# A change to a kernel

A Trainium2 kernel in Tile. Each change is traced through the code before it is run; then its result is given, and at the end why.

## The inputs

From the reference program:

~~~python
D_MODEL = 2048
BATCH = 1
SEQ = 2048
DEPTH = 1
D_MIX = D_MODEL
W_POOL = D_MIX // 2
W_LRU = D_MIX - W_POOL
POOL_WINDOWS = (2, 4, 8, 16)
N_POOL_GROUPS = len(POOL_WINDOWS)
POOL_GROUP = W_POOL // N_POOL_GROUPS
N_LRU_HEADS = 4
LRU_HEAD = W_LRU // N_LRU_HEADS
N_DIR = 2
CONV_WIDTH = 4
LRU_C = 8.0
EPS = 1e-6
kernel_name = "bidir_hybrid_pool_rglru_block"
_first_inputs = setup_inputs
_narrow_inputs = setup_inputs
~~~

The reference program's inputs, by name, type and shape:

~~~text
x: float32 [1, 2048, 2048]
c: float32 [1, 2048]
norm_g: float32 [1, 2048]
w_ada: float32 [1, 2048, 6144]
b_ada: float32 [1, 6144]
w_in: float32 [1, 2048, 4096]
b_in: float32 [1, 4096]
w_pool: float32 [1, 4, 256, 256]
b_pool: float32 [1, 4, 256]
pool_scale: float32 [1, 1024]
conv_w: float32 [1, 4, 1024]
conv_b: float32 [1, 1024]
w_gate: float32 [1, 2, 4, 256, 512]
b_gate: float32 [1, 2, 4, 512]
lru_lambda: float32 [1, 2, 1024]
out_norm_pool_g: float32 [1, 1024]
out_norm_lru_g: float32 [1, 1024]
w_out: float32 [1, 2048, 2048]
b_out: float32 [1, 2048]
final_norm_g: float32 [2048]
~~~

## The kernel

This version passes the check below.

~~~python
from collections import defaultdict
from contextlib import ExitStack
import concourse.bass as bass
import concourse.tile as tile
from concourse import mybir
from concourse._compat import with_exitstack
F32 = mybir.dt.float32
F32R = mybir.dt.float32r
AF = mybir.ActivationFunctionType
ALU = mybir.AluOpType
D = 2048
S = 2048
EPS = 1e-6
TB = 512
PAD = 8
WINDOWS = (2, 4, 8, 16)
GROUPS = [("L", 0), ("P", 3), ("L", 1), ("L", 2), ("P", 2), ("L", 3), ("P", 1), ("P", 0)]
PAIRS = [1, 4, 6, 7, 0, 2, 3, 5]
_sizes = [("norm_g", 16), ("b_ada", 48), ("b_in", 32), ("b_pool", 8), ("pool_scale", 8), ("conv_w", 32),
          ("conv_b", 8), ("b_gate", 32), ("lam", 16), ("gn_pool", 8), ("gn_lru", 8)]
VO = {}
_o = 0
for _n, _m in _sizes:
    VO[_n] = _o
    _o += _m
NV = _o
EO = {}
_o = 128
for _w in WINDOWS:
    EO[_w] = _o
    _o += _w - 1
NC = _o
@with_exitstack
def layer(ctx: ExitStack, tc: tile.TileContext, xc, xn, c, wada, win, wgate, wpool, wout, vecs, consts, bout, fng, out):
    nc = tc.nc
    pool = lambda name, bufs, **kw: ctx.enter_context(tc.tile_pool(name=name, bufs=bufs, **kw))
    one = pool("one", 1)
    s_p = pool("s", 8)
    m_p = pool("m", 3)
    raw_p = pool("raw", 7)
    big_p = pool("big", 8)
    tmp_p = pool("tmp", 10)
    gw_p = pool("gw", 1)
    uch_p = pool("uch", 1)
    dram = pool("dram", 1, space=bass.MemoryType.DRAM)
    ps_m = pool("ps_m", 5, space=bass.MemoryType.PSUM)
    ps_x = pool("ps_x", 3, space=bass.MemoryType.PSUM)
    def raw(name):
        return raw_p.tile([128, 2, TB], F32, tag="raw", name=name)
    def tmp(name):
        return tmp_p.tile([128, TB + 16], F32, tag="tmp", name=name)
    def big(name):
        return big_p.tile([128, S + 2 * PAD], F32, tag="big", name=name)
    def pm():
        return ps_m.tile([128, TB], F32, tag="pm", name="pm")
    def px():
        return ps_x.tile([128, TB], F32, tag="px", name="px")
    load = nc.sync.dma_start
    store = nc.sync.dma_start
    act = nc.scalar.activation
    vtt = nc.vector.tensor_tensor
    stt = nc.vector.scalar_tensor_tensor
    ptt = nc.gpsimd.tensor_tensor
    vec = one.tile([128, NV], F32, name="vec")
    cst = one.tile([128, NC], F32, name="cst")
    ones = one.tile([128, 128], F32, name="ones")
    epsc = one.tile([128, 1], F32, name="epsc")
    mod = one.tile([128, 48], F32, name="mod")
    sc = one.tile([128, 16], F32, name="sc")
    shv = one.tile([128, 16], F32, name="shv")
    gcol = one.tile([128, 16], F32, name="gcol")
    bias = one.tile([128, 8, 4], F32, name="bias")
    sp8 = one.tile([128, 16], F32, name="sp8")
    sp4 = one.tile([128, 16], F32, name="sp4")
    pbias = one.tile([128, 8], F32, name="pbias")
    carry = one.tile([128, 2, 2], F32, name="carry")
    ssq = one.tile([128, 16, 4], F32, name="ssq")
    rst = one.tile([128, 16], F32, name="rst")
    def V(name, i, n=1):
        return vec[:, VO[name] + i:VO[name] + i + n]
    gscr = [[dram.tile([128, 2, TB], F32, name=f"gs{g}_{t}") for t in range(4)] for g in range(8)]
    hscr = [[dram.tile([128, 2, TB], F32, name=f"hs{g}_{t}") for t in range(4)] for g in range(4)]
    yscr = [[dram.tile([128, 2, TB], F32, name=f"ys{g}_{t}") for t in range(4)] for g in range(8)]
    rscr = [dram.tile([128, TB], F32, name=f"rs{t}") for t in range(4)]
    bg = defaultdict(list)
    def at(t, fn, *a):
        bg[t].append((fn, a))
    NT1 = 256
    NT = 384
    def where1(t):
        g, i = divmod(t, 32)
        if g == 0 and i < 16:
            return 0, i % 2, i // 2
        return g, i // 8, i % 8
    def where2(t):
        i = t - NT1
        return i // 32, i // 8 % 4, i % 8
    S_t = {}
    M_t = {}
    xraw = {}
    wraw = {}
    yraw = {}
    xacc = {}
    def m_load(t):
        if t >= NT:
            return
        r = raw("xr")
        if t < NT1:
            g, tb, p = where1(t)
            load(out=r, in_=xc[tb, p])
        else:
            tb, dc, p = where2(t)
            load(out=r, in_=wout[p, dc])
        xraw[t] = r
    def m_split(t):
        if t >= NT:
            return
        r = xraw.pop(t)
        m = m_p.tile([128, 2, 2, TB], F32R, tag="m", name="m")
        mf = m.bitcast(F32)
        act(out=m[:, 0], in_=r, func=AF.Copy)
        vtt(out=m[:, 1], in0=r, in1=mf[:, 0], op=ALU.subtract)
        M_t[t] = m
        if t < 32:
            g, tb, p = where1(t)
            if tb % 2 == 0 and p == 0:
                xacc["t"] = big("xacc")
            a = xacc["t"][:, tb % 2 * 1024:tb % 2 * 1024 + 1024].rearrange("p (j t) -> p j t", j=2)
            if p == 0:
                act(out=a, in_=r, func=AF.Square)
            else:
                act(out=r, in_=r, func=AF.Square)
                ptt(out=a, in0=a, in1=r, op=ALU.add)
            if p == 7:
                ptt(out=a[:, 0], in0=a[:, 0], in1=a[:, 1], op=ALU.add)
                xacc[tb] = a[:, 0]
    def w_load(g, p):
        r = raw("wr")
        load(out=r, in_=win[g, p])
        wraw[g, p] = r
    cacc = {}
    def c_acc(g, p, r):
        if p == 0:
            cacc[g] = tmp("cacc")
        a = cacc[g][:, :TB]
        for j in range(2):
            k = 2 * p + j
            if k == 0:
                nc.vector.tensor_scalar(out=a, in0=r[:, j], scalar1=shv[:, 0:1], scalar2=None, op0=ALU.mult)
            else:
                stt(out=a, in0=r[:, j], scalar=shv[:, k:k + 1], in1=a, op0=ALU.mult, op1=ALU.add)
    def c_fin(g):
        a = cacc.pop(g)
        ps = px()
        for n in range(4):
            nc.tensor.matmul(out=ps[:, n:n + 1], lhsT=a[:, n * 128:(n + 1) * 128], rhs=ones[:, 0:1], start=True, stop=True)
        vtt(out=bias[:, g], in0=ps[:, 0:4], in1=V("b_in", 4 * g, 4), op=ALU.add)
    def w_split(g, p, with_c):
        r = wraw.pop((g, p))
        s = s_p.tile([128, 2, 2, TB], F32R, tag="s", name="s")
        sf = s.bitcast(F32)
        for j in range(2):
            k = 2 * p + j
            act(out=s[:, 0, j], in_=r[:, j], func=AF.Copy, scale=sc[:, k:k + 1])
            stt(out=s[:, 1, j], in0=r[:, j], scalar=sc[:, k:k + 1], in1=sf[:, 0, j], op0=ALU.mult, op1=ALU.subtract)
        if with_c:
            c_acc(g, p, r)
        S_t[g, p] = s
    def y_load(tb, p):
        r = raw("yr")
        load(out=r, in_=yscr[PAIRS[p]][tb])
        yraw[tb, p] = r
    def y_split(tb, p):
        r = yraw.pop((tb, p))
        s = s_p.tile([128, 2, 2, TB], F32R, tag="s", name="s")
        sf = s.bitcast(F32)
        rn = sq[GROUPS[PAIRS[p]][0]][:, tb * TB:(tb + 1) * TB]
        for j in range(2):
            vtt(out=r[:, j], in0=r[:, j], in1=rn, op=ALU.mult)
        act(out=s[:, 0], in_=r, func=AF.Copy)
        vtt(out=s[:, 1], in0=r, in1=sf[:, 0], op=ALU.subtract)
        S_t[8 + tb, p] = s
    def mm3(ps, a, asl, b, j, first, last, jb=None):
        nc.tensor.matmul(out=ps, lhsT=a[:, 0, j, asl], rhs=b[:, 0, j], start=first, stop=False)
        nc.tensor.matmul(out=ps, lhsT=a[:, 0, j, asl], rhs=b[:, 1, j], start=False, stop=False)
        nc.tensor.matmul(out=ps, lhsT=a[:, 1, j, asl], rhs=b[:, 0, j], start=False, stop=last)
    ada_t = {}
    cact = {}
    def make_cact():
        t = big("cact")[:, :D]
        load(out=t, in_=c.broadcast_to([128, D]))
        cact["t"] = t
    def cact_silu():
        act(out=cact["t"], in_=cact["t"], func=AF.Silu)
    def ada_load(i):
        t = big("ada")[:, :D]
        load(out=t, in_=wada[i])
        ada_t[i] = t
    def ada_dot(i):
        t = ada_t.pop(i)
        nc.vector.tensor_tensor_reduce(out=t, in0=t, in1=cact["t"], op0=ALU.mult, op1=ALU.add, scale=1.0, scalar=0.0,
                                       accum_out=mod[:, i:i + 1])
    def scale_fin(p):
        sl = slice(2 * p, 2 * p + 2)
        v = sc[:, sl]
        vtt(out=v, in0=mod[:, 16 + 2 * p:18 + 2 * p], in1=V("b_ada", 16 + 2 * p, 2), op=ALU.add)
        stt(out=v, in0=v, scalar=1.0, in1=V("norm_g", 2 * p, 2), op0=ALU.add, op1=ALU.mult)
    def shift_fin(i):
        vtt(out=shv[:, i:i + 1], in0=mod[:, i:i + 1], in1=V("b_ada", i), op=ALU.add)
    def rms_chain(src, n, dst):
        ps = px()
        nc.tensor.matmul(out=ps, lhsT=ones, rhs=src, start=True, stop=True)
        act(out=dst, in_=ps, func=AF.Sqrt, scale=1.0 / n, bias=epsc)
        nc.vector.reciprocal(out=dst, in_=dst)
    R_t = {}
    def x_rms(tb):
        r = tmp("rx")
        rms_chain(xacc.pop(tb), D, r[:, :TB])
        store(out=rscr[tb], in_=r[:, :TB])
        R_t[tb] = r
    def r_load(tb):
        r = tmp("rl")
        load(out=r[:, :TB], in_=rscr[tb])
        R_t[tb] = r
    u_t = {}
    g_t = {}
    sq = {}
    def u_alloc(g):
        u_t[g] = []
        for i in range(2):
            u = big(f"u{i}")
            nc.gpsimd.memset(u[:, 0:PAD], 0.0)
            nc.gpsimd.memset(u[:, PAD + S:], 0.0)
            u_t[g].append(u)
    def usl(tb):
        return slice(PAD + tb * TB, PAD + (tb + 1) * TB)
    def evac_raw(g, tb, banks):
        if g not in u_t:
            u_alloc(g)
        gr = raw("gr")
        for n, ps in enumerate(banks):
            dst = u_t[g][n][:, usl(tb)] if n < 2 else gr[:, n - 2]
            if n % 2 == 0:
                act(out=dst, in_=ps, func=AF.Copy)
            else:
                nc.vector.tensor_copy(dst, ps)
        g_t[g, tb] = gr
    def evac_fix(g, tb):
        r = R_t.pop(tb)[:, :TB]
        gr = g_t.pop((g, tb))
        for n in range(4):
            dst = u_t[g][n][:, usl(tb)] if n < 2 else gr[:, n - 2]
            ptt(out=dst, in0=dst, in1=r, op=ALU.mult)
        store(out=gscr[g][tb], in_=gr)
    def evac(g, tb, banks):
        if g not in u_t:
            u_alloc(g)
        r = R_t.pop(tb)[:, :TB]
        gr = raw("gr")
        for n, ps in enumerate(banks):
            dst = u_t[g][n][:, usl(tb)] if n < 2 else gr[:, n - 2]
            vtt(out=dst, in0=ps, in1=r, op=ALU.mult)
        store(out=gscr[g][tb], in_=gr)
    def add_bias(g, tb):
        for i in range(2):
            v = u_t[g][i][:, usl(tb)]
            act(out=v, in_=v, func=AF.Identity, bias=bias[:, g, i:i + 1])
    gw = {}
    gwr = {}
    def gw_load(h, d):
        gwr["r"] = raw("gwr")
        load(out=gwr["r"], in_=wgate[h, d])
    def gw_split():
        r = gwr.pop("r")
        w = gw_p.tile([128, 2, 2, TB], F32R, tag="gw", name="gw")
        act(out=w[:, 0], in_=r, func=AF.Copy)
        vtt(out=w[:, 1], in0=r, in1=w.bitcast(F32)[:, 0], op=ALU.subtract)
        gw["t"] = w
    def sq_alloc(kind):
        t = big("sq" + kind)[:, :S]
        nc.gpsimd.memset(t, 0.0)
        sq[kind] = t
    def lru_unit(g, h, d, tb, b, last):
        U = u_t[g]
        us = slice(PAD - 2 + tb * TB, PAD - 2 + (tb + 1) * TB)
        st = {}
        def conv():
            for i in range(2):
                q = 2 * h + i
                a = tmp("cv")[:, :TB]
                for k in range(4):
                    src = U[i][:, PAD - 2 + k + tb * TB:PAD - 2 + k + (tb + 1) * TB]
                    cw = V("conv_w", 8 * k + q)
                    if k == 0:
                        nc.vector.tensor_scalar(out=a, in0=src, scalar1=cw, scalar2=V("conv_b", q), op0=ALU.mult, op1=ALU.add)
                    else:
                        stt(out=a if k < 3 else U[i][:, us], in0=src, scalar=cw, in1=a, op0=ALU.mult, op1=ALU.add)
        def split():
            st["x"] = x = uch_p.tile([128, 2, 2, TB], F32R, tag="uch", name="uch")
            for i in range(2):
                act(out=x[:, 0, i], in_=U[i][:, us], func=AF.Copy)
                vtt(out=x[:, 1, i], in0=U[i][:, us], in1=x.bitcast(F32)[:, 0, i], op=ALU.subtract)
        def gates(i):
            for w in range(2):
                ps = px()
                m = 2 * w + i
                for j in range(2):
                    mm3(ps, gw["t"], slice(m * 128, (m + 1) * 128), st["x"], j, j == 0, j == 1)
                st["ps", w, i] = ps
        def sig(i):
            for w in range(2):
                v = tmp("ri"[w] + "g")[:, :TB]
                act(out=v, in_=st.pop(("ps", w, i)), func=AF.Sigmoid, bias=V("b_gate", (d * 4 + h) * 4 + 2 * w + i))
                st["ri"[w], i] = v
            ptt(out=st["i", i], in0=st["i", i], in1=U[i][:, us], op=ALU.mult)
        def expo():
            for i in range(2):
                q = d * 8 + 2 * h + i
                t = tmp("th")[:, :TB]
                act(out=t, in_=st["r", i], func=AF.Tanh, scale=sp4[:, q:q + 1])
                st["t", i] = t
            for i in range(2):
                q = d * 8 + 2 * h + i
                act(out=st["r", i], in_=st["r", i], func=AF.Exp, scale=sp8[:, q:q + 1])
        def scan():
            for i in range(2):
                act(out=st["t", i], in_=st["t", i], func=AF.Sqrt)
            if d == 0:
                st["h"] = raw("hf")
            for i in range(2):
                a, t, bx = st["r", i], st["t", i], st["i", i]
                stt(out=t, in0=a, scalar=1.0, in1=t, op0=ALU.add, op1=ALU.mult)
                vtt(out=bx, in0=bx, in1=t, op=ALU.mult)
                first = tb == (0 if d == 0 else 3)
                init = 0.0 if first else carry[:, d, i:i + 1]
                if d == 0:
                    o = st["h"][:, i]
                    nc.vector.tensor_tensor_scan(out=o, data0=a, data1=bx, initial=init, op0=ALU.mult, op1=ALU.add)
                    end = o[:, TB - 1:TB]
                else:
                    o = t
                    nc.vector.tensor_tensor_scan(out=o[:, ::-1], data0=a[:, ::-1], data1=bx[:, ::-1], initial=init,
                                                 op0=ALU.mult, op1=ALU.add)
                    end = o[:, 0:1]
                if tb != (3 if d == 0 else 0):
                    nc.vector.tensor_copy(carry[:, d, i:i + 1], end)
            if d == 0:
                store(out=hscr[h][tb], in_=st["h"])
        def reload():
            st["hf"] = raw("hl")
            load(out=st["hf"], in_=hscr[h][tb])
            st["g"] = raw("gl")
            load(out=st["g"], in_=gscr[g][tb])
        def merge():
            hf, gr = st["hf"], st["g"]
            for i in range(2):
                ptt(out=hf[:, i], in0=hf[:, i], in1=st["t", i], op=ALU.add)
                act(out=gr[:, i], in_=gr[:, i], func=AF.Silu, bias=bias[:, g, 2 + i:3 + i])
            for i in range(2):
                stt(out=gr[:, i], in0=hf[:, i], scalar=V("gn_lru", 2 * h + i), in1=gr[:, i], op0=ALU.mult, op1=ALU.mult)
                act(out=hf[:, i], in_=hf[:, i], func=AF.Square)
                v = sq["L"][:, tb * TB:(tb + 1) * TB]
                ptt(out=v, in0=v, in1=hf[:, i], op=ALU.add)
            store(out=yscr[g][tb], in_=gr)
            if last:
                del u_t[g]
        if d == 0:
            at(b, conv)
        at(b, split)
        at(b + 1, gates, 0)
        at(b + 2, sig, 0)
        at(b + 2, gates, 1)
        at(b + 3, sig, 1)
        at(b + 3, expo)
        at(b + 4, scan)
        if d == 1:
            at(b + 3, reload)
            at(b + 5, merge)
    def pool_unit(g, q, tb, b, last):
        w = WINDOWS[q]
        lo = w // 2
        hi = w - lo - 1
        st = {}
        def sums():
            if tb == 0:
                r = raw("pwr")
                load(out=r[:, :, :256], in_=wpool[q])
                pw = raw_p.tile([128, 2, 2, 256], F32R, tag="raw", name="pw")
                act(out=pw[:, 0], in_=r[:, :, :256], func=AF.Copy)
                vtt(out=pw[:, 1], in0=r[:, :, :256], in1=pw.bitcast(F32)[:, 0], op=ALU.subtract)
                gw["p"] = pw
            U = u_t[g]
            st["x"] = x = uch_p.tile([128, 2, 2, TB], F32R, tag="uch", name="uch")
            for i in range(2):
                t = tmp("pt")
                n = TB + w - 2
                o = PAD + tb * TB - lo
                eng = vtt
                eng(out=t[:, :n], in0=U[i][:, o:o + n], in1=U[i][:, o + 1:o + 1 + n], op=ALU.add)
                k = 2
                while k < w:
                    n -= k
                    eng(out=t[:, :n], in0=t[:, :n], in1=t[:, k:k + n], op=ALU.add)
                    k *= 2
                t = t[:, :TB]
                if tb == 0:
                    vtt(out=t[:, :lo], in0=t[:, :lo], in1=cst[:, EO[w]:EO[w] + lo], op=ALU.mult)
                if tb == 3 and hi:
                    vtt(out=t[:, TB - hi:], in0=t[:, TB - hi:], in1=cst[:, EO[w] + lo:EO[w] + lo + hi], op=ALU.mult)
                stt(out=t, in0=t, scalar=1.0 / w, in1=U[i][:, usl(tb)], op0=ALU.mult, op1=ALU.subtract)
                act(out=x[:, 0, i], in_=t, func=AF.Copy)
                vtt(out=x[:, 1, i], in0=t, in1=x.bitcast(F32)[:, 0, i], op=ALU.subtract)
            if last:
                del u_t[g]
        def mix():
            for m in range(2):
                ps = px()
                for j in range(2):
                    mm3(ps, gw["p"], slice(m * 128, (m + 1) * 128), st["x"], j, j == 0, j == 1)
                st["ps", m] = ps
            st["g"] = raw("gl")
            load(out=st["g"], in_=gscr[g][tb])
        def fin():
            gr = st["g"]
            for m in range(2):
                c_ = 2 * q + m
                y = tmp("py")[:, :TB]
                act(out=y, in_=st.pop(("ps", m)), func=AF.Identity, scale=V("pool_scale", c_), bias=pbias[:, c_:c_ + 1])
                st["y", m] = y
            for m in range(2):
                act(out=gr[:, m], in_=gr[:, m], func=AF.Silu, bias=bias[:, g, 2 + m:3 + m])
            for m in range(2):
                y = st["y", m]
                stt(out=gr[:, m], in0=y, scalar=V("gn_pool", 2 * q + m), in1=gr[:, m], op0=ALU.mult, op1=ALU.mult)
                act(out=y, in_=y, func=AF.Square)
                v = sq["P"][:, tb * TB:(tb + 1) * TB]
                ptt(out=v, in0=v, in1=y, op=ALU.add)
            store(out=yscr[g][tb], in_=gr)
        at(b, sums)
        at(b + 1, mix)
        at(b + 2, fin)
    def softplus():
        t = tmp("sp")
        lam = V("lam", 0, 16)
        e, s, s2, q = (t[:, 16 * i:16 * i + 16] for i in range(4))
        act(out=e, in_=lam, func=AF.Abs)
        act(out=e, in_=e, func=AF.Exp, scale=-1.0)
        nc.vector.tensor_scalar(out=s, in0=e, scalar1=2.0, scalar2=None, op0=ALU.add)
        nc.vector.reciprocal(out=s, in_=s)
        vtt(out=s, in0=s, in1=e, op=ALU.mult)
        vtt(out=s2, in0=s, in1=s, op=ALU.mult)
        nc.vector.tensor_scalar(out=q, in0=s2, scalar1=2.0 / 17, scalar2=2.0 / 15, op0=ALU.mult, op1=ALU.add)
        for k in (13, 11, 9, 7, 5, 3, 1):
            vtt(out=q, in0=q, in1=s2, op=ALU.mult)
            nc.vector.tensor_scalar(out=q, in0=q, scalar1=2.0 / k, scalar2=None, op0=ALU.add)
        vtt(out=q, in0=q, in1=s, op=ALU.mult)
        nc.vector.tensor_scalar(out=e, in0=lam, scalar1=-1.0, scalar2=0.0, op0=ALU.mult, op1=ALU.max)
        vtt(out=q, in0=q, in1=e, op=ALU.add)
        nc.vector.tensor_scalar(out=sp8, in0=q, scalar1=-8.0, scalar2=None, op0=ALU.mult)
        nc.vector.tensor_scalar(out=sp4, in0=q, scalar1=4.0, scalar2=None, op0=ALU.mult)
        vtt(out=pbias, in0=V("b_pool", 0, 8), in1=V("pool_scale", 0, 8), op=ALU.mult)
    o_t = {}
    fin = {}
    def o_load(tb, t):
        o = big("o")[:, :D]
        load(out=o, in_=xn[(4 * tb + t) * 128:(4 * tb + t + 1) * 128])
        o_t[tb, t] = o
    def o_add(tb, t):
        o = o_t[tb, t]
        ptt(out=o, in0=o, in1=fin["gb"], op=ALU.add)
    def rows_load():
        fin["gb"] = gw_p.tile([128, D], F32, tag="gw", name="gb")
        load(out=fin["gb"], in_=bout.broadcast_to([128, D]))
        fin["fg"] = uch_p.tile([128, D], F32, tag="uch", name="fg")
        load(out=fin["fg"], in_=fng.broadcast_to([128, D]))
    def gate_rows(i):
        if i == 0:
            fin["gate"] = big("gate")[:, :D]
        t = tmp("dg")
        for j in range(4):
            k = 4 * i + j
            nc.vector.tensor_scalar(out=t[:, j * 128:(j + 1) * 128], in0=cst[:, 0:128], scalar1=gcol[:, k:k + 1], scalar2=None,
                                    op0=ALU.mult)
        ps = px()
        nc.tensor.matmul(out=ps, lhsT=ones, rhs=t[:, :TB], start=True, stop=True)
        nc.vector.tensor_copy(fin["gate"][:, i * TB:(i + 1) * TB], ps)
        if i == 3:
            ptt(out=fin["gb"], in0=fin["gb"], in1=fin["gate"], op=ALU.mult)
    def out_evac(tb, dc, banks):
        ds = slice(dc * TB, (dc + 1) * TB)
        for t, ps in enumerate(banks):
            v = tmp("ov")[:, :TB]
            o = o_t[tb, t]
            vtt(out=v, in0=ps, in1=fin["gate"][:, ds], op=ALU.mult)
            vtt(out=o[:, ds], in0=o[:, ds], in1=v, op=ALU.add)
            act(out=v, in_=o[:, ds], func=AF.Square, accum_out=ssq[:, 4 * tb + t, dc:dc + 1])
    def out_row(tb, t):
        i = 4 * tb + t
        o = o_t.pop((tb, t))
        s = ssq[:, i]
        r = rst[:, i:i + 1]
        vtt(out=s[:, 0:2], in0=s[:, 0:2], in1=s[:, 2:4], op=ALU.add)
        vtt(out=r, in0=s[:, 0:1], in1=s[:, 1:2], op=ALU.add)
        act(out=r, in_=r, func=AF.Sqrt, scale=1.0 / D, bias=epsc)
        nc.vector.reciprocal(out=r, in_=r)
        stt(out=o, in0=o, scalar=r, in1=fin["fg"], op0=ALU.mult, op1=ALU.mult)
        store(out=out[i * 128:(i + 1) * 128], in_=o)
    LA = 5
    for i in range(16):
        at(12 + i, ada_load, i)
        at(16 + i, ada_dot, i)
        at(16 + i, shift_fin, i)
    at(20, softplus)
    at(15, x_rms, 0)
    at(16, evac_fix, 0, 0)
    at(16, x_rms, 1)
    at(17, evac_fix, 0, 1)
    at(22, x_rms, 2)
    at(30, x_rms, 3)
    def c_again(g, p):
        c_acc(g, p, wraw.pop((g, p)))
    for g, b in ((0, 33), (1, 42)):
        for p in range(8):
            at(b + p - 3, w_load, g, p)
            at(b + p, c_again, g, p)
        at(b + 8, c_fin, g)
    for tb in range(4):
        at(42, add_bias, 0, tb)
        at(max(52, 32 + 8 * tb + 8), add_bias, 1, tb)
    for g in range(2, 8):
        at(32 * g, c_fin, g)
        for tb in range(4):
            at(32 * g + 8 * tb + 8, add_bias, g, tb)
    for g in range(1, 8):
        for tb in range(4):
            at(32 * g + 8 * tb + 4, r_load, tb)
    at(98, make_cact)
    at(102, cact_silu)
    for i in range(16):
        at(102 + 2 * i, ada_load, 32 + i)
        at(103 + 2 * i, ada_dot, 32 + i)
    def gate_fin():
        vtt(out=gcol, in0=mod[:, 32:48], in1=V("b_ada", 32, 16), op=ALU.add)
    at(134, gate_fin)
    L_START = {0: (43, 68), 2: (98, 123), 3: (149, 174), 5: (200, 225)}
    at(68, sq_alloc, "L")
    at(70, sq_alloc, "P")
    for g, (f, r) in L_START.items():
        h = GROUPS[g][1]
        at(f - 3, gw_load, h, 0)
        at(f, gw_split)
        at(r - 3, gw_load, h, 1)
        at(r, gw_split)
    P_START = {1: (71, 77, 83, 89), 4: (164, 170, 177, 183), 6: (209, 221, 228, 234), 7: (240, 246, 250, 256)}
    units = []
    for g, (f, r) in L_START.items():
        for i in range(4):
            units.append((f + 6 * i, "L", g, 0, i, False))
            units.append((r + 6 * i, "L", g, 1, 3 - i, i == 3))
    for g, bs in P_START.items():
        for tb, b in enumerate(bs):
            units.append((b, "P", g, 0, tb, tb == 3))
    for tb in range(4):
        for i in range(4):
            at(NT1 + 32 * tb + 3 + i, o_load, tb, i)
            at(NT1 + 32 * tb + 4 + i, o_add, tb, i)
    def start_unit(u):
        b, kind, g, d, tb, last = u
        if kind == "L":
            lru_unit(g, GROUPS[g][1], d, tb, b, last)
        else:
            pool_unit(g, GROUPS[g][1], tb, b, last)
    rn_at = [(246, 0, "P"), (250, 0, "L")] + [(256 + 2 * tb + k, tb, kind) for tb in (1, 2, 3) for k, kind in enumerate("PL")]
    def rn(tb, kind):
        v = sq[kind][:, tb * TB:(tb + 1) * TB]
        rms_chain(v, S // 2, v)
    for t, tb, kind in rn_at:
        at(t, rn, tb, kind)
    at(258, rows_load)
    for i in range(4):
        at(258 + i // 2, gate_rows, i)
    nc.gpsimd.memset(ones, 1.0)
    nc.gpsimd.memset(epsc, EPS)
    make_cact()
    load(out=vec, in_=vecs)
    ada_load(16)
    ada_load(17)
    w_load(0, 0)
    m_load(0)
    m_load(1)
    ada_load(18)
    ada_load(19)
    load(out=cst, in_=consts)
    cact_silu()
    def s_step(p):
        ada_dot(16 + 2 * p)
        ada_dot(17 + 2 * p)
        scale_fin(p)
        w_split(0, p, False)
    s_step(0)
    m_split(0)
    m_split(1)
    banks = {}
    for t in range(NT):
        if t < 16:
            if t % 2 == 0:
                p = t // 2
                if p + 1 < 8:
                    w_load(0, p + 1)
                m_load(t + 2)
                m_load(t + 3)
                if p + 2 < 8:
                    ada_load(16 + 2 * p + 4)
                    ada_load(16 + 2 * p + 5)
            if t >= 14:
                m_load(t + 4)
        else:
            m_load(t + 4)
        if t < NT1:
            g, tb, p = where1(t)
            key = (g, tb)
            sk = g
            if t >= 24 and t % 32 >= 24 and g < 7:
                w_load(g + 1, p)
        else:
            tb, dc, p = where2(t)
            key = (8 + tb, dc)
            sk = 8 + tb
        if t < 14:
            if t % 2 == 0:
                s_step(t // 2 + 1)
        m_split(t + 2)
        if 25 <= t < NT1 and (t - 25) % 32 < 8 and (t - 25) // 32 < 7:
            w_split((t - 25) // 32 + 1, (t - 25) % 32, t >= 57)
        if t >= 249 and (t - 249) % 32 < 8 and (t - 249) // 32 < 4:
            y_load((t - 249) // 32, (t - 249) % 32)
            y_split((t - 249) // 32, (t - 249) % 32)
        if p == 0:
            if t == 0:
                banks[key] = [px(), px(), px(), pm()]
            else:
                banks[key] = [px(), px(), px(), pm()] if t >= NT1 and dc % 2 else [pm() for _ in range(4)]
        bk = banks[key]
        s, m = S_t[sk, p], M_t.pop(t)
        for n in range(4):
            for j in range(2):
                mm3(bk[n], s, slice(n * 128, (n + 1) * 128), m, j, p == 0 and j == 0, p == 7 and j == 1)
        if t >= NT1 and dc == 3 or t < NT1 and tb == 3:
            del S_t[sk, p]
        if p == 7:
            del banks[key]
            if t < 16:
                evac_raw(g, tb, bk)
            elif t < NT1:
                evac(g, tb, bk)
            else:
                out_evac(tb, dc, bk)
                if dc == 3:
                    for i in range(4):
                        out_row(tb, i)
        for u in units:
            if u[0] == t:
                start_unit(u)
        for fn, a in bg.pop(t, ()):
            fn(*a)
_INS = ["xc", "xn", "c", "wada", "win", "wgate", "wpool", "wout", "vecs", "consts", "bout", "fng"]
def _lay_out(x, c, norm_g, w_ada, b_ada, w_in, b_in, w_pool, b_pool, pool_scale, conv_w, conv_b, w_gate, b_gate,
             lru_lambda, out_norm_pool_g, out_norm_lru_g, w_out, b_out, final_norm_g):
    import numpy as np
    a = {}
    a["xn"] = x[0]
    a["xc"] = x[0].reshape(4, TB, 8, 2, 128).transpose(0, 2, 4, 3, 1)
    a["c"] = c
    a["wada"] = w_ada[0].T.reshape(48, 128, D)
    cols = []
    for kind, i in GROUPS:
        u = 1024 + 256 * i if kind == "L" else 256 * i
        cols += [slice(u, u + 256), slice(2048 + u, 2048 + u + 256)]
    w = np.concatenate([w_in[0][:, s] for s in cols], axis=1)
    a["win"] = w.reshape(8, 2, 128, 8, 512).transpose(3, 0, 2, 1, 4)
    bi = np.concatenate([b_in[0][s] for s in cols])
    a["wgate"] = w_gate[0].reshape(2, 4, 2, 128, 512).transpose(1, 0, 3, 2, 4)
    a["wpool"] = w_pool[0].reshape(4, 2, 128, 256).transpose(0, 2, 1, 3)
    rows = []
    for g in PAIRS:
        kind, i = GROUPS[g]
        r = 1024 + 256 * i if kind == "L" else 256 * i
        rows.append(w_out[0][r:r + 256].reshape(2, 128, 4, 512).transpose(2, 1, 0, 3))
    a["wout"] = np.stack(rows)
    parts = {"norm_g": norm_g, "b_ada": b_ada, "b_in": bi, "b_pool": b_pool, "pool_scale": pool_scale, "conv_w": conv_w,
             "conv_b": conv_b, "b_gate": b_gate, "lam": lru_lambda, "gn_pool": out_norm_pool_g, "gn_lru": out_norm_lru_g}
    a["vecs"] = np.concatenate([parts[n].reshape(m, 128).T for n, m in _sizes], axis=1)
    k = np.zeros((128, NC), np.float32)
    k[:, :128] = np.eye(128, dtype=np.float32)
    for w_ in WINDOWS:
        lo = w_ // 2
        hi = w_ - lo - 1
        for t in range(lo):
            k[:, EO[w_] + t] = w_ / (t + hi + 1)
        for t in range(hi):
            k[:, EO[w_] + lo + t] = w_ / (lo + hi - t)
    a["consts"] = k
    a["bout"] = b_out
    a["fng"] = final_norm_g.reshape(1, D)
    return {n: np.ascontiguousarray(v) for n, v in a.items()}
def kernel(**inputs):
    import concourse.bacc as bacc
    from concourse.bass_utils import run_bass_kernel_spmd
    nc = bacc.Bacc("TRN2", target_bir_lowering=False, num_devices=1, dynamic_dma_scratch_size=1024)
    laid = _lay_out(**inputs)
    arrays, args = {}, []
    for name in _INS:
        a = laid[name]
        arrays[f"in_{name}_dram"] = a
        args.append(nc.dram_tensor(f"in_{name}_dram", a.shape, mybir.dt.from_np(a.dtype), kind="ExternalInput").ap())
    args.append(nc.dram_tensor("out_0_dram", (S, D), F32, kind="ExternalOutput").ap())
    with tile.TileContext(nc) as tc:
        layer(tc, *args)
    r = run_bass_kernel_spmd(nc, [arrays], core_ids=[0])
    return r.results[0]["out_0_dram"].reshape(1, S, D)
~~~

## The check

Each version is built for the chip and then run in the instruction-level simulator with its race detector on. The run must end, and the outputs must be finite and agree with the reference within bounds. A version can fail by a data race, a semaphore race, a deadlock, NaN or inf, wrong values, a read of memory that it has not written, or a refusal by the build. The simulator fills memory that was never written with NaN and refuses most reads of bytes that still belong to an earlier tile. Tile gives a tile its slot at its first write; tiles of one tag take their slots in the order in which the code first writes them, while other ready work may be reordered; a deadlock over slots is found when the kernel is built.

## Change 1, to the kernel above

~~~diff
--- before.py
+++ after.py
@@ -60,7 +60,6 @@
     act = nc.scalar.activation
     vtt = nc.vector.tensor_tensor
     stt = nc.vector.scalar_tensor_tensor
-    ptt = nc.gpsimd.tensor_tensor
     vec = one.tile([128, NV], F32, name="vec")
     cst = one.tile([128, NC], F32, name="cst")
     ones = one.tile([128, 128], F32, name="ones")
@@ -69,7 +68,7 @@
     sc = one.tile([128, 16], F32, name="sc")
     shv = one.tile([128, 16], F32, name="shv")
     gcol = one.tile([128, 16], F32, name="gcol")
-    bias = one.tile([128, 8, 4], F32, name="bias")
+    bias = one.tile([128, 4], F32, name="bias")
     sp8 = one.tile([128, 16], F32, name="sp8")
     sp4 = one.tile([128, 16], F32, name="sp4")
     pbias = one.tile([128, 8], F32, name="pbias")
@@ -81,6 +80,7 @@
     gscr = [[dram.tile([128, 2, TB], F32, name=f"gs{g}_{t}") for t in range(4)] for g in range(8)]
     hscr = [[dram.tile([128, 2, TB], F32, name=f"hs{g}_{t}") for t in range(4)] for g in range(4)]
     yscr = [[dram.tile([128, 2, TB], F32, name=f"ys{g}_{t}") for t in range(4)] for g in range(8)]
+    xscr = [[dram.tile([128, 2, TB], F32, name=f"xs{t}_{p}") for p in range(8)] for t in range(4)]
     rscr = [dram.tile([128, TB], F32, name=f"rs{t}") for t in range(4)]
     bg = defaultdict(list)
     def at(t, fn, *a):
@@ -107,7 +107,7 @@
         r = raw("xr")
         if t < NT1:
             g, tb, p = where1(t)
-            load(out=r, in_=xc[tb, p])
+            load(out=r, in_=xc[tb, p] if g < 2 else xscr[tb][p])
         else:
             tb, dc, p = where2(t)
             load(out=r, in_=wout[p, dc])
@@ -116,55 +116,75 @@
         if t >= NT:
             return
         r = xraw.pop(t)
-        m = m_p.tile([128, 2, 2, TB], F32R, tag="m", name="m")
+        if 32 <= t < 64:
+            modulate(t, r)
+        if t == NT - 1:
+            m = big_p.tile([128, 2, 2, TB], F32R, tag="big", name="ml")
+        else:
+            m = m_p.tile([128, 2, 2, TB], F32R, tag="m", name="m")
         mf = m.bitcast(F32)
         act(out=m[:, 0], in_=r, func=AF.Copy)
         vtt(out=m[:, 1], in0=r, in1=mf[:, 0], op=ALU.subtract)
         M_t[t] = m
         if t < 32:
-            g, tb, p = where1(t)
-            if tb % 2 == 0 and p == 0:
-                xacc["t"] = big("xacc")
-            a = xacc["t"][:, tb % 2 * 1024:tb % 2 * 1024 + 1024].rearrange("p (j t) -> p j t", j=2)
-            if p == 0:
-                act(out=a, in_=r, func=AF.Square)
-            else:
-                act(out=r, in_=r, func=AF.Square)
-                ptt(out=a, in0=a, in1=r, op=ALU.add)
-            if p == 7:
-                ptt(out=a[:, 0], in0=a[:, 0], in1=a[:, 1], op=ALU.add)
-                xacc[tb] = a[:, 0]
+            squares(t, r)
+    def modulate(t, r):
+        g, tb, p = where1(t)
+        if p == 0:
+            r_load(tb)
+        rr = R_t[tb][:, :TB]
+        for j in range(2):
+            k = 2 * p + j
+            stt(out=r[:, j], in0=r[:, j], scalar=sc[:, k:k + 1], in1=rr, op0=ALU.mult, op1=ALU.mult)
+            act(out=r[:, j], in_=r[:, j], func=AF.Identity, bias=shv[:, k:k + 1])
+        store(out=xscr[tb][p], in_=r)
+    def squares(t, r):
+        g, tb, p = where1(t)
+        if tb % 2 == 0 and p == 0:
+            xacc["t"] = big("xacc")
+        a = xacc["t"][:, tb % 2 * 1024:tb % 2 * 1024 + 1024].rearrange("p (j t) -> p j t", j=2)
+        if p == 0:
+            act(out=a, in_=r, func=AF.Square)
+        else:
+            act(out=r, in_=r, func=AF.Square)
+            vtt(out=a, in0=a, in1=r, op=ALU.add)
+        if p == 7:
+            vtt(out=a[:, 0], in0=a[:, 0], in1=a[:, 1], op=ALU.add)
+            xacc[tb] = a[:, 0]
     def w_load(g, p):
         r = raw("wr")
         load(out=r, in_=win[g, p])
         wraw[g, p] = r
     cacc = {}
-    def c_acc(g, p, r):
+    def c_acc(p):
+        r = wraw.pop((0, p))
         if p == 0:
-            cacc[g] = tmp("cacc")
-        a = cacc[g][:, :TB]
+            cacc[0] = tmp("cacc")
+        a = cacc[0][:, :TB]
         for j in range(2):
             k = 2 * p + j
             if k == 0:
                 nc.vector.tensor_scalar(out=a, in0=r[:, j], scalar1=shv[:, 0:1], scalar2=None, op0=ALU.mult)
             else:
                 stt(out=a, in0=r[:, j], scalar=shv[:, k:k + 1], in1=a, op0=ALU.mult, op1=ALU.add)
-    def c_fin(g):
-        a = cacc.pop(g)
+    def c_fin():
+        a = cacc.pop(0)
         ps = px()
         for n in range(4):
             nc.tensor.matmul(out=ps[:, n:n + 1], lhsT=a[:, n * 128:(n + 1) * 128], rhs=ones[:, 0:1], start=True, stop=True)
-        vtt(out=bias[:, g], in0=ps[:, 0:4], in1=V("b_in", 4 * g, 4), op=ALU.add)
-    def w_split(g, p, with_c):
+        vtt(out=bias, in0=ps[:, 0:4], in1=V("b_in", 0, 4), op=ALU.add)
+    def w_split(g, p):
         r = wraw.pop((g, p))
         s = s_p.tile([128, 2, 2, TB], F32R, tag="s", name="s")
         sf = s.bitcast(F32)
-        for j in range(2):
-            k = 2 * p + j
-            act(out=s[:, 0, j], in_=r[:, j], func=AF.Copy, scale=sc[:, k:k + 1])
-            stt(out=s[:, 1, j], in0=r[:, j], scalar=sc[:, k:k + 1], in1=sf[:, 0, j], op0=ALU.mult, op1=ALU.subtract)
-        if with_c:
-            c_acc(g, p, r)
+        if g:
+            act(out=s[:, 0], in_=r, func=AF.Copy)
+            vtt(out=s[:, 1], in0=r, in1=sf[:, 0], op=ALU.subtract)
+        else:
+            for j in range(2):
+                v = sc[:, 2 * p + j:2 * p + j + 1]
+                act(out=s[:, 0, j], in_=r[:, j], func=AF.Copy, scale=v)
+                stt(out=s[:, 1, j], in0=r[:, j], scalar=v, in1=sf[:, 0, j], op0=ALU.mult, op1=ALU.subtract)
         S_t[g, p] = s
     def y_load(tb, p):
         r = raw("yr")
@@ -184,12 +204,53 @@
         nc.tensor.matmul(out=ps, lhsT=a[:, 0, j, asl], rhs=b[:, 0, j], start=first, stop=False)
         nc.tensor.matmul(out=ps, lhsT=a[:, 0, j, asl], rhs=b[:, 1, j], start=False, stop=False)
         nc.tensor.matmul(out=ps, lhsT=a[:, 1, j, asl], rhs=b[:, 0, j], start=False, stop=last)
+    def step(bk, sk, p, m, tiles, by_j=False):
+        s = S_t[sk, p]
+        for n, j in [(n, j) for j in range(2) for n in tiles] if by_j else [(n, j) for n in tiles for j in range(2)]:
+            mm3(bk[n], s, slice(n * 128, (n + 1) * 128), m, j, p == 0 and j == 0, p == 7 and j == 1)
     ada_t = {}
     cact = {}
+    H = D // 2
     def make_cact():
         t = big("cact")[:, :D]
         load(out=t, in_=c.broadcast_to([128, D]))
         cact["t"] = t
+    def first_halves():
+        t = cact["t"] = big("cact")[:, :D]
+        a = ada_t[16] = big("ada")[:, :D]
+        for h in range(2):
+            hs = slice(h * H, (h + 1) * H)
+            load(out=t[:, hs], in_=c[:, hs].broadcast_to([128, H]))
+            load(out=a[:, hs], in_=wada[16, :, hs])
+        load(out=vec, in_=vecs)
+        r = wraw[0, 0] = raw("wr")
+        x = xraw[0] = raw("xr")
+        for j in range(2):
+            load(out=r[:, j], in_=win[0, 0, :, j])
+            load(out=x[:, j], in_=xc[0, 0, :, j])
+            if j == 0:
+                ada_load(17)
+        for h in range(2):
+            hs = slice(h * H, (h + 1) * H)
+            act(out=t[:, hs], in_=t[:, hs], func=AF.Silu)
+            nc.vector.tensor_tensor_reduce(out=a[:, hs], in0=a[:, hs], in1=t[:, hs], op0=ALU.mult, op1=ALU.add, scale=1.0,
+                                           scalar=0.0, accum_out=mod[:, 16:17] if h == 0 else rst[:, 0:1])
+        vtt(out=mod[:, 16:17], in0=mod[:, 16:17], in1=rst[:, 0:1], op=ALU.add)
+        ada_t.pop(16)
+        s_t = S_t[0, 0] = s_p.tile([128, 2, 2, TB], F32R, tag="s", name="s")
+        m = M_t[0] = m_p.tile([128, 2, 2, TB], F32R, tag="m", name="m")
+        sf, mf = s_t.bitcast(F32), m.bitcast(F32)
+        for j in range(2):
+            if j:
+                ada_dot(17)
+            act(out=m[:, 0, j], in_=x[:, j], func=AF.Copy)
+            vtt(out=m[:, 1, j], in0=x[:, j], in1=mf[:, 0, j], op=ALU.subtract)
+            v = sc[:, j:j + 1]
+            vtt(out=v, in0=mod[:, 16 + j:17 + j], in1=V("b_ada", 16 + j), op=ALU.add)
+            stt(out=v, in0=v, scalar=1.0, in1=V("norm_g", j), op0=ALU.add, op1=ALU.mult)
+            act(out=s_t[:, 0, j], in_=r[:, j], func=AF.Copy, scale=v)
+            stt(out=s_t[:, 1, j], in0=r[:, j], scalar=v, in1=sf[:, 0, j], op0=ALU.mult, op1=ALU.subtract)
+        squares(0, x)
     def cact_silu():
         act(out=cact["t"], in_=cact["t"], func=AF.Silu)
     def ada_load(i):
@@ -240,31 +301,33 @@
         gr = raw("gr")
         for n, ps in enumerate(banks):
             dst = u_t[g][n][:, usl(tb)] if n < 2 else gr[:, n - 2]
-            if n % 2 == 0:
-                act(out=dst, in_=ps, func=AF.Copy)
-            else:
-                nc.vector.tensor_copy(dst, ps)
+            act(out=dst, in_=ps, func=AF.Copy)
         g_t[g, tb] = gr
     def evac_fix(g, tb):
         r = R_t.pop(tb)[:, :TB]
         gr = g_t.pop((g, tb))
         for n in range(4):
             dst = u_t[g][n][:, usl(tb)] if n < 2 else gr[:, n - 2]
-            ptt(out=dst, in0=dst, in1=r, op=ALU.mult)
+            vtt(out=dst, in0=dst, in1=r, op=ALU.mult)
         store(out=gscr[g][tb], in_=gr)
     def evac(g, tb, banks):
         if g not in u_t:
             u_alloc(g)
-        r = R_t.pop(tb)[:, :TB]
         gr = raw("gr")
         for n, ps in enumerate(banks):
             dst = u_t[g][n][:, usl(tb)] if n < 2 else gr[:, n - 2]
-            vtt(out=dst, in0=ps, in1=r, op=ALU.mult)
+            act(out=dst, in_=ps, func=AF.Identity, bias=V("b_in", 4 * g + n))
         store(out=gscr[g][tb], in_=gr)
-    def add_bias(g, tb):
+    def add_bias(tb):
         for i in range(2):
-            v = u_t[g][i][:, usl(tb)]
-            act(out=v, in_=v, func=AF.Identity, bias=bias[:, g, i:i + 1])
+            v = u_t[0][i][:, usl(tb)]
+            act(out=v, in_=v, func=AF.Identity, bias=bias[:, i:i + 1])
+    def silu(g, gr):
+        if g == 0:
+            for i in range(2):
+                act(out=gr[:, i], in_=gr[:, i], func=AF.Silu, bias=bias[:, 2 + i:3 + i])
+        else:
+            act(out=gr, in_=gr, func=AF.Silu)
     gw = {}
     gwr = {}
     def gw_load(h, d):
@@ -292,7 +355,7 @@
                     src = U[i][:, PAD - 2 + k + tb * TB:PAD - 2 + k + (tb + 1) * TB]
                     cw = V("conv_w", 8 * k + q)
                     if k == 0:
-                        nc.vector.tensor_scalar(out=a, in0=src, scalar1=cw, scalar2=V("conv_b", q), op0=ALU.mult, op1=ALU.add)
+                        act(out=a, in_=src, func=AF.Identity, scale=cw, bias=V("conv_b", q))
                     else:
                         stt(out=a if k < 3 else U[i][:, us], in0=src, scalar=cw, in1=a, op0=ALU.mult, op1=ALU.add)
         def split():
@@ -312,7 +375,7 @@
                 v = tmp("ri"[w] + "g")[:, :TB]
                 act(out=v, in_=st.pop(("ps", w, i)), func=AF.Sigmoid, bias=V("b_gate", (d * 4 + h) * 4 + 2 * w + i))
                 st["ri"[w], i] = v
-            ptt(out=st["i", i], in0=st["i", i], in1=U[i][:, us], op=ALU.mult)
+            vtt(out=st["i", i], in0=st["i", i], in1=U[i][:, us], op=ALU.mult)
         def expo():
             for i in range(2):
                 q = d * 8 + 2 * h + i
@@ -353,14 +416,14 @@
             load(out=st["g"], in_=gscr[g][tb])
         def merge():
             hf, gr = st["hf"], st["g"]
-            for i in range(2):
-                ptt(out=hf[:, i], in0=hf[:, i], in1=st["t", i], op=ALU.add)
-                act(out=gr[:, i], in_=gr[:, i], func=AF.Silu, bias=bias[:, g, 2 + i:3 + i])
+            silu(g, gr)
+            for i in range(2):
+                vtt(out=hf[:, i], in0=hf[:, i], in1=st["t", i], op=ALU.add)
             for i in range(2):
                 stt(out=gr[:, i], in0=hf[:, i], scalar=V("gn_lru", 2 * h + i), in1=gr[:, i], op0=ALU.mult, op1=ALU.mult)
                 act(out=hf[:, i], in_=hf[:, i], func=AF.Square)
                 v = sq["L"][:, tb * TB:(tb + 1) * TB]
-                ptt(out=v, in0=v, in1=hf[:, i], op=ALU.add)
+                vtt(out=v, in0=v, in1=hf[:, i], op=ALU.add)
             store(out=yscr[g][tb], in_=gr)
             if last:
                 del u_t[g]
@@ -427,14 +490,13 @@
                 y = tmp("py")[:, :TB]
                 act(out=y, in_=st.pop(("ps", m)), func=AF.Identity, scale=V("pool_scale", c_), bias=pbias[:, c_:c_ + 1])
                 st["y", m] = y
-            for m in range(2):
-                act(out=gr[:, m], in_=gr[:, m], func=AF.Silu, bias=bias[:, g, 2 + m:3 + m])
+            silu(g, gr)
             for m in range(2):
                 y = st["y", m]
                 stt(out=gr[:, m], in0=y, scalar=V("gn_pool", 2 * q + m), in1=gr[:, m], op0=ALU.mult, op1=ALU.mult)
                 act(out=y, in_=y, func=AF.Square)
                 v = sq["P"][:, tb * TB:(tb + 1) * TB]
-                ptt(out=v, in0=v, in1=y, op=ALU.add)
+                vtt(out=v, in0=v, in1=y, op=ALU.add)
             store(out=yscr[g][tb], in_=gr)
         at(b, sums)
         at(b + 1, mix)
@@ -467,7 +529,7 @@
         o_t[tb, t] = o
     def o_add(tb, t):
         o = o_t[tb, t]
-        ptt(out=o, in0=o, in1=fin["gb"], op=ALU.add)
+        vtt(out=o, in0=o, in1=fin["gb"], op=ALU.add)
     def rows_load():
         fin["gb"] = gw_p.tile([128, D], F32, tag="gw", name="gb")
         load(out=fin["gb"], in_=bout.broadcast_to([128, D]))
@@ -485,55 +547,46 @@
         nc.tensor.matmul(out=ps, lhsT=ones, rhs=t[:, :TB], start=True, stop=True)
         nc.vector.tensor_copy(fin["gate"][:, i * TB:(i + 1) * TB], ps)
         if i == 3:
-            ptt(out=fin["gb"], in0=fin["gb"], in1=fin["gate"], op=ALU.mult)
-    def out_evac(tb, dc, banks):
+            vtt(out=fin["gb"], in0=fin["gb"], in1=fin["gate"], op=ALU.mult)
+    def out_evac(tb, dc, banks, tiles):
         ds = slice(dc * TB, (dc + 1) * TB)
-        for t, ps in enumerate(banks):
+        for t in tiles:
             v = tmp("ov")[:, :TB]
             o = o_t[tb, t]
-            vtt(out=v, in0=ps, in1=fin["gate"][:, ds], op=ALU.mult)
+            vtt(out=v, in0=banks[t], in1=fin["gate"][:, ds], op=ALU.mult)
             vtt(out=o[:, ds], in0=o[:, ds], in1=v, op=ALU.add)
             act(out=v, in_=o[:, ds], func=AF.Square, accum_out=ssq[:, 4 * tb + t, dc:dc + 1])
-    def out_row(tb, t):
+    def out_row(tb, t, parts):
         i = 4 * tb + t
         o = o_t.pop((tb, t))
         s = ssq[:, i]
         r = rst[:, i:i + 1]
-        vtt(out=s[:, 0:2], in0=s[:, 0:2], in1=s[:, 2:4], op=ALU.add)
-        vtt(out=r, in0=s[:, 0:1], in1=s[:, 1:2], op=ALU.add)
+        vtt(out=s[:, 0:1], in0=s[:, 0:1], in1=s[:, 1:2], op=ALU.add)
+        vtt(out=s[:, 0:1], in0=s[:, 0:1], in1=s[:, 2:3], op=ALU.add)
+        vtt(out=r, in0=s[:, 0:1], in1=s[:, 3:4], op=ALU.add)
         act(out=r, in_=r, func=AF.Sqrt, scale=1.0 / D, bias=epsc)
         nc.vector.reciprocal(out=r, in_=r)
-        stt(out=o, in0=o, scalar=r, in1=fin["fg"], op0=ALU.mult, op1=ALU.mult)
-        store(out=out[i * 128:(i + 1) * 128], in_=o)
+        n = D // parts
+        for q in range(parts):
+            ds = slice(q * n, (q + 1) * n)
+            stt(out=o[:, ds], in0=o[:, ds], scalar=r, in1=fin["fg"][:, ds], op0=ALU.mult, op1=ALU.mult)
+            store(out=out[i * 128:(i + 1) * 128, ds], in_=o[:, ds])
     LA = 5
     for i in range(16):
-        at(12 + i, ada_load, i)
-        at(16 + i, ada_dot, i)
-        at(16 + i, shift_fin, i)
+        b = 17 + i * 5 // 4
+        at(b - 4, ada_load, i)
+        at(b, ada_dot, i)
+        at(b, shift_fin, i)
     at(20, softplus)
-    at(15, x_rms, 0)
-    at(16, evac_fix, 0, 0)
-    at(16, x_rms, 1)
-    at(17, evac_fix, 0, 1)
-    at(22, x_rms, 2)
-    at(30, x_rms, 3)
-    def c_again(g, p):
-        c_acc(g, p, wraw.pop((g, p)))
-    for g, b in ((0, 33), (1, 42)):
-        for p in range(8):
-            at(b + p - 3, w_load, g, p)
-            at(b + p, c_again, g, p)
-        at(b + 8, c_fin, g)
+    for tb, b in enumerate((17, 18, 24, 32)):
+        at(b, x_rms, tb)
+        at(b + 1 + tb % 2, evac_fix, 0, tb)
+    for p in range(8):
+        at(35 + p, w_load, 0, p)
+        at(38 + p, c_acc, p)
+    at(46, c_fin)
     for tb in range(4):
-        at(42, add_bias, 0, tb)
-        at(max(52, 32 + 8 * tb + 8), add_bias, 1, tb)
-    for g in range(2, 8):
-        at(32 * g, c_fin, g)
-        for tb in range(4):
-            at(32 * g + 8 * tb + 8, add_bias, g, tb)
-    for g in range(1, 8):
-        for tb in range(4):
-            at(32 * g + 8 * tb + 4, r_load, tb)
+        at(46, add_bias, tb)
     at(98, make_cact)
     at(102, cact_silu)
     for i in range(16):
@@ -542,7 +595,7 @@
     def gate_fin():
         vtt(out=gcol, in0=mod[:, 32:48], in1=V("b_ada", 32, 16), op=ALU.add)
     at(134, gate_fin)
-    L_START = {0: (43, 68), 2: (98, 123), 3: (149, 174), 5: (200, 225)}
+    L_START = {0: (47, 72), 2: (98, 123), 3: (149, 174), 5: (200, 225)}
     at(68, sq_alloc, "L")
     at(70, sq_alloc, "P")
     for g, (f, r) in L_START.items():
@@ -551,7 +604,7 @@
         at(f, gw_split)
         at(r - 3, gw_load, h, 1)
         at(r, gw_split)
-    P_START = {1: (71, 77, 83, 89), 4: (164, 170, 177, 183), 6: (209, 221, 228, 234), 7: (240, 246, 250, 256)}
+    P_START = {1: (75, 81, 87, 93), 4: (164, 170, 177, 183), 6: (209, 221, 228, 234), 7: (240, 246, 250, 256)}
     units = []
     for g, (f, r) in L_START.items():
         for i in range(4):
@@ -563,7 +616,7 @@
     for tb in range(4):
         for i in range(4):
             at(NT1 + 32 * tb + 3 + i, o_load, tb, i)
-            at(NT1 + 32 * tb + 4 + i, o_add, tb, i)
+            at(NT1 + 32 * tb + 4 + i - (i > 2), o_add, tb, i)
     def start_unit(u):
         b, kind, g, d, tb, last = u
         if kind == "L":
@@ -576,29 +629,21 @@
         rms_chain(v, S // 2, v)
     for t, tb, kind in rn_at:
         at(t, rn, tb, kind)
-    at(258, rows_load)
+    at(257, rows_load)
     for i in range(4):
-        at(258 + i // 2, gate_rows, i)
+        at(257 + i // 2, gate_rows, i)
     nc.gpsimd.memset(ones, 1.0)
     nc.gpsimd.memset(epsc, EPS)
-    make_cact()
-    load(out=vec, in_=vecs)
-    ada_load(16)
-    ada_load(17)
-    w_load(0, 0)
-    m_load(0)
+    first_halves()
     m_load(1)
     ada_load(18)
     ada_load(19)
     load(out=cst, in_=consts)
-    cact_silu()
     def s_step(p):
         ada_dot(16 + 2 * p)
         ada_dot(17 + 2 * p)
         scale_fin(p)
-        w_split(0, p, False)
-    s_step(0)
-    m_split(0)
+        w_split(0, p)
     m_split(1)
     banks = {}
     for t in range(NT):
@@ -631,7 +676,7 @@
                 s_step(t // 2 + 1)
         m_split(t + 2)
         if 25 <= t < NT1 and (t - 25) % 32 < 8 and (t - 25) // 32 < 7:
-            w_split((t - 25) // 32 + 1, (t - 25) % 32, t >= 57)
+            w_split((t - 25) // 32 + 1, (t - 25) % 32)
         if t >= 249 and (t - 249) % 32 < 8 and (t - 249) // 32 < 4:
             y_load((t - 249) // 32, (t - 249) % 32)
             y_split((t - 249) // 32, (t - 249) % 32)
@@ -641,23 +686,27 @@
             else:
                 banks[key] = [px(), px(), px(), pm()] if t >= NT1 and dc % 2 else [pm() for _ in range(4)]
         bk = banks[key]
-        s, m = S_t[sk, p], M_t.pop(t)
-        for n in range(4):
-            for j in range(2):
-                mm3(bk[n], s, slice(n * 128, (n + 1) * 128), m, j, p == 0 and j == 0, p == 7 and j == 1)
-        if t >= NT1 and dc == 3 or t < NT1 and tb == 3:
+        if t < NT - 4:
+            step(bk, sk, p, M_t.pop(t), range(4), t == 0)
+        if t < NT - 4 and (t >= NT1 and dc == 3 or t < NT1 and tb == 3):
             del S_t[sk, p]
         if p == 7:
             del banks[key]
-            if t < 16:
+            if t < 32:
                 evac_raw(g, tb, bk)
             elif t < NT1:
                 evac(g, tb, bk)
-            else:
-                out_evac(tb, dc, bk)
+            elif t < NT - 1:
+                out_evac(tb, dc, bk, range(4))
                 if dc == 3:
                     for i in range(4):
-                        out_row(tb, i)
+                        at(t + 2 + i, out_row, tb, i, 1)
+            else:
+                for i in range(4):
+                    for q in range(4, 8):
+                        step(bk, sk, q, M_t[t - 7 + q], (i,))
+                    out_evac(tb, dc, bk, (i,))
+                    out_row(tb, i, 4 if i == 3 else 2)
         for u in units:
             if u[0] == t:
                 start_unit(u)
~~~

### Trace

1. Inventory, in diff order.
 - `ptt` is removed.
 - `bias` shrinks from [128,8,4] to [128,4].
 - `xscr` is added: 32 DRAM tiles.
 - `m_load` reads `xscr` for g >= 2.
 - `m_split` gains `modulate` for 32 <= t < 64, and a `big`-tag tile for t = 383.
 - `squares` is split out and its adds run on VectorE.
 - `c_acc`/`c_fin` serve group 0 only.
 - `w_split` leaves weights unscaled for g > 0.
 - `step` and `first_halves` are new.
 - `evac_raw` runs on ScalarE and now covers t < 32; `evac` adds `b_in`.
 - `silu`, the conv's first tap, `out_evac`, `out_row` and the split stores change.
 - Shift, rms, L0 and P1 times move; `rows_load`/`gate_rows` go from 258 to 257.
 - The last four steps are regrouped by output tile.

2. Does any `ptt` use survive? The old uses were in the squares block, `evac_fix`, `sig`, `merge` (two), the pool `fin`, `o_add` and `gate_rows`. Each has a `vtt` replacement. Callers of `w_split`, `c_acc` and `c_fin` match the new signatures. Names resolve.

3. Start-up. `first_halves` writes both halves of `cact`, and `ada_t[16]` is reduced in two parts, into `mod[:, 16:17]` and `rst[:, 0:1]`, then summed. `rst` is rewritten only in `out_row`. For j = 1, `ada_dot(17)` precedes the read of `mod[:, 17:18]`, and `vec` is loaded first. `win[0, 0, :, j]` and `xc[0, 0, :, j]` are [128,512], matching `r[:, j]` and `x[:, j]`. `S_t[0,0]` and `M_t[0]` are full in both j. `squares(0, x)` creates `xacc["t"]` before `m_split(1)` needs it. The loop starts at `s_step(1)`, so chunk 0 is not repeated.

4. Step t = 0 with `by_j`: four banks (px, px, px, pm) each get start at j = 0, then accumulate at j = 1. Each group owns its bank, so the zero-region rule of the Trainium skill's PSUM page does no harm.

5. Order of the rms values. Squares for tb 0 and 1 end in `m_split(14)`, `m_split(15)` at loops 12 and 13; `x_rms` runs at 17 and 18. tb 2 ends at 21, rms 24; tb 3 ends at 29, rms 32. `evac_fix` runs at 18, 20, 25, 34, and `evac_raw` at 14, 15, 23, 31. Each `R_t` and `g_t` key exists before its pop.

6. Does `modulate` read anything early? `m_split(32+p)` runs at loop 30+p and needs `shv` columns 2p, 2p+1. `shift_fin(i)` is at 17 + i*5//4: columns 8, 9 at 27, 28 against loop 34; columns 14, 15 at 34, 35 against loop 37. `rscr` loads occur at loops 30, 38, 46, 54, after stores at 17, 18, 24, 32. `R_t[3]` is popped at 34 and refilled at 54. No early read.

7. `xscr`: `xscr[0][0]` is stored at loop 30 and first loaded by `m_load(64)` at 60; `xscr[3][7]` is stored at 61 and loaded at 91. `r` is not overwritten after the store because `squares` is only for t < 32. The DRAM tiles are tracked, so the load waits on the store.

8. Values. Group 0 computes r*(x@(sc*W)), then adds shift@W + b_in. Groups 1 to 7 compute (x*sc*r + shv)@W + `V("b_in", 4 * g + n)`. These are equal. Gates for g > 0 are stored biased, so `silu` without bias is right; g = 0 still uses `bias[:, 2+i]`. `c_acc` runs 38..45, `c_fin` at 46 is registered before `add_bias` at 46, and conv starts at 47.

9. Raw tag, 7 slots. At t = 94 there are xr 97, 98, wr, hl, gl and pw, plus the new xr: 7; `w_load` asks for an eighth. `m_split(96)` frees one and needs no later raw tile. At 95 `gwr` may similarly wait, but the stores and `merge` go on without it. At 38..45, three xr, three wr and a passing gr fit. No cycle.

10. Big tag, 8 slots. At t = 16, cact, two xacc, u0, u1 and ada 0..2 fill it, and ada 3 is the ninth; `ada_dot(0)` at 17 frees one without another big tile. At t = 71 to 93: u0, u1 and u2 pairs plus two sq make 8; cact comes at 98, after the first two pairs end at 93. At 291 the two sq, gate, o(0,2), o(0,3) and o(1,0) make 6. At 381, gate, four o tiles and `ml` fit, as the sq tiles end at 352.

11. Single-slot `uch`: does `fg` at 257 block the pool unit begun at 256? `rows_load` is registered before `mix`, so `fg`'s first write precedes the last reads of `st["x"]` in code. The load must wait for `mix`'s matmuls. Those need `gw["p"]`, `st["x"]` and px slots; px goes first to `gate_rows` 0 and 1, which need `cst`, `gcol`, tmp and a big slot, not `fg`. Even with the SP queue stalled at `fg`, every load those matmuls need was issued earlier; `mix`'s own `gscr` load feeds only `fin`. There is no cycle. `gb` takes the gw slot, whose last reader was at 245.

12. Other L0/P1 shifts: `uch` alternates L 72 (gates to 74), P 75 (mix 76), L 78, and so on to L 90, P 93. The gw reload at 72 follows the last forward gates at 67. `merge` from 77 follows `sq_alloc` at 68.

13. The tail. t = 376..379 run q = 0..3. At 383 the loop runs q = 4..7 per tile using `M_t[380..383]`; the first three fill m_p once 379 is read, and the fourth is the big tile. Start and stop are each set once per bank. `S_t[11,4..7]` is kept. `out_evac` for tile i precedes `out_row(3, i)`, and ssq columns 0..2 are older. Deferred rows for tb 2 land at 353..356, inside the loop. `o_add` for i = 3 shares 262 with its load, registered after it.

14. Legality. ScalarE takes [P,1] scale and bias, as the Trainium skill's ScalarE page allows; VectorE reads at most one PSUM tensor per instruction; all operands start at partition 0. GpSimd keeps only memsets into SBUF.

15. Weighing: no fault was met. The riskiest new access is `fg`'s early claim on the single `uch` slot, closed by `mix`'s `mm3(ps, gw["p"], ..., st["x"], ...)` depending on nothing behind it. Next is the `xscr` round trip, closed by `store(out=xscr[tb][p], in_=r)` preceding every load. A pass is forecast.

Verdict before the run: it passes the check (chance of passing: 87 in 100).

### Result

The version passed the check.

## Why change 1 passed

A near version read memory that it had not written, or went out of bounds:

~~~text
RuntimeError: Attempt to read data for sbuf tensor shv_93 (id: 12) accessed memory that's uninitialized
~~~

From that version to this one:

~~~diff
--- before.py
+++ after.py
@@ -574,5 +574,5 @@
     LA = 5
     for i in range(16):
-        b = 17 + i * 4 // 3
+        b = 17 + i * 5 // 4
         at(b - 4, ada_load, i)
         at(b, ada_dot, i)
~~~

Group 1's pass now rewrites x before the split. `modulate` reads `bias=shv[:, k:k + 1]` with k = 2p and 2p + 1, and it runs inside `m_split(32 + p)`, which is loop 30 + p. Columns 14 and 15 are therefore read at loop 37, and within that loop `m_split(t + 2)` stands before `bg.pop(t, ())`. A `shift_fin(15)` registered for loop 37 comes after its reader.

The near version's `b = 17 + i * 4 // 3` gives 17 + 20 = 37 for i = 15, and 35 for i = 14. Column 15 alone is read before any instruction has written it. Tile orders a read only behind writes already traced, so the simulator finds NaN-filled bytes. The message names `shv_93`; that the pair is this read and column 15 is likely, since the message gives no column.

`b = 17 + i * 5 // 4` puts i = 15 at 17 + 18 = 35, two loops ahead, and i = 14 at 34. Columns 0 and 1 are written at 17 and 18 and read at loop 30. Every column precedes its reader in code, which is the rule that decides the case; it comes from the code and the stated behaviour of the simulator.

In the earlier passing kernel the first reader of `shv` was `c_again` at 33, after the last `shift_fin` at 31.

On a chip. No chip run of this version is shown, and a pass in the simulator leaves that open.

The trace in hindsight. The forecast was right. Step 6 decided it: columns 14, 15 at 34, 35 against loop 37, and columns 8, 9 at 27, 28 against loop 34, all recount correctly.

Step 9 is false in "xr 97, 98, wr, hl, gl and pw, plus the new xr": the held pair is 96 and 97, and the new tile is 98. The total of 7 stands.

The pass settles the slot doubts of steps 9, 10 and 11 for the build, and the reads of `xscr` for the simulator. No step rested on left-out lines.

To carry over. When a change gives a column-wise constant an earlier reader, compute the writer's trip and the reader's trip for the last column, and where they are equal check which call comes first inside the loop body.
